# A change to a kernel

A Trainium2 kernel in Tile for eight cores. Each change is traced through the code before it is run; then its result is given, and at the end why.

## The reference

~~~python
import jax, jax.numpy as jnp
from jax import lax
import numpy as np
D_MODEL = 4096
BATCH = 1
SEQ = 256
DEPTH = 1
HEAD_DIM = 128
DILATED_GROUPS = ((128, 1), (512, 4), (2048, 16))
N_GROUPS = len(DILATED_GROUPS)
HEADS_PER_GROUP = D_MODEL // 512
N_HEADS = HEADS_PER_GROUP * N_GROUPS
QKV_WIDTH = N_HEADS * HEAD_DIM
ATTN_WIDTH = HEADS_PER_GROUP * HEAD_DIM
FOURIER_WIDTH = D_MODEL // 2
FOURIER_GROUPS = 8
FOURIER_GROUP_DIM = FOURIER_WIDTH // FOURIER_GROUPS
N_BRANCHES = 2
ROPE_THETA = 10000.0
NORM_EPS = 1e-6
NEG_INF = -1e30
IN_SPLITS = (QKV_WIDTH, QKV_WIDTH, QKV_WIDTH, ATTN_WIDTH, FOURIER_WIDTH, FOURIER_WIDTH, N_BRANCHES * D_MODEL)
IN_WIDTH = sum(IN_SPLITS)
kernel_name = "hybrid_dilated_attn_fnet_gated_block"
def rms_norm(x, gain):
    xf = x.astype(jnp.float32)
    y = xf * lax.rsqrt(jnp.mean(xf * xf, axis=-1, keepdims=True) + NORM_EPS)
    return (y * gain.astype(jnp.float32)).astype(x.dtype)
def rotary(t, positions):
    half = t.shape[-1] // 2
    inv_freq = ROPE_THETA ** (-jnp.arange(half, dtype=jnp.float32) * (2.0 / t.shape[-1]))
    ang = positions.astype(jnp.float32)[:, None] * inv_freq[None, :]
    cos = jnp.cos(ang)[None, :, None, :]
    sin = jnp.sin(ang)[None, :, None, :]
    t1, t2 = t[..., :half], t[..., half:]
    return jnp.concatenate([t1 * cos - t2 * sin, t2 * cos + t1 * sin], axis=-1)
def banded_attention(q, k, v, radius):
    n, L, h, dh = q.shape
    blk = radius
    nb = -(-L // blk)
    pad = nb * blk - L
    q = jnp.pad(q, ((0, 0), (0, pad), (0, 0), (0, 0))).reshape(n, nb, blk, h, dh)
    kv_pad = ((0, 0), (blk, pad + blk), (0, 0), (0, 0))
    k = jnp.pad(k, kv_pad).reshape(n, nb + 2, blk, h, dh)
    v = jnp.pad(v, kv_pad).reshape(n, nb + 2, blk, h, dh)
    def neighbours(t):
        return jnp.concatenate([t[:, :-2], t[:, 1:-1], t[:, 2:]], axis=2)
    kb, vb = neighbours(k), neighbours(v)
    s = jnp.einsum('nbqhd,nbkhd->nbhqk', q, kb) * (dh ** -0.5)
    qpos = jnp.arange(nb)[:, None] * blk + jnp.arange(blk)[None, :]
    kpos = (jnp.arange(nb)[:, None] - 1) * blk + jnp.arange(3 * blk)[None, :]
    rel = kpos[:, None, :] - qpos[:, :, None]
    valid = (jnp.abs(rel) <= radius) & (kpos[:, None, :] >= 0) & (kpos[:, None, :] < L)
    s = jnp.where(valid[None, :, None], s, NEG_INF)
    lse = jax.nn.logsumexp(s, axis=-1)
    p = jnp.exp(s - lse[..., None])
    o = jnp.einsum('nbhqk,nbkhd->nbqhd', p, vb).reshape(n, nb * blk, h, dh)[:, :L]
    lse = lse.transpose(0, 1, 3, 2).reshape(n, nb * blk, h)[:, :L]
    return o, lse
def dilated_attention(q, k, v, window, dilation):
    b, s, h, dh = q.shape
    sub = s // dilation
    def to_classes(t):
        return t.reshape(b, sub, dilation, h, dh).transpose(0, 2, 1, 3, 4).reshape(b * dilation, sub, h, dh)
    o, lse = banded_attention(to_classes(q), to_classes(k), to_classes(v), window // (2 * dilation))
    o = o.reshape(b, dilation, sub, h, dh).transpose(0, 2, 1, 3, 4).reshape(b, s, h, dh)
    lse = lse.reshape(b, dilation, sub, h).transpose(0, 2, 1, 3).reshape(b, s, h)
    return o, lse
def setup_float32(seed: int = 0) -> dict:
    key = jax.random.key(0)
    ks = jax.random.split(key, 9)
    f32 = jnp.float32
    x = jax.random.normal(ks[0], (BATCH, SEQ, D_MODEL), f32)
    norm_gain = 1.0 + 0.02 * jax.random.normal(ks[1], (DEPTH, D_MODEL), f32)
    w_in = jax.random.normal(ks[2], (DEPTH, D_MODEL, IN_WIDTH), f32) * D_MODEL ** -0.5
    gate_bias = 0.01 * jax.random.normal(ks[3], (DEPTH, N_BRANCHES * D_MODEL), f32)
    w_branch_attn = jax.random.normal(ks[4], (DEPTH, ATTN_WIDTH, D_MODEL), f32) * ATTN_WIDTH ** -0.5
    w_branch_fourier = jax.random.normal(ks[5], (DEPTH, FOURIER_WIDTH, D_MODEL), f32) * FOURIER_WIDTH ** -0.5
    w_out = jax.random.normal(ks[6], (DEPTH, D_MODEL, D_MODEL), f32) * D_MODEL ** -0.5
    final_norm_gain = 1.0 + 0.02 * jax.random.normal(ks[7], (D_MODEL,), f32)
    return {"x": x, "norm_gain": norm_gain, "w_in": w_in, "gate_bias": gate_bias,
            "w_branch_attn": w_branch_attn, "w_branch_fourier": w_branch_fourier,
            "w_out": w_out, "final_norm_gain": final_norm_gain}
def reference_float32(x, norm_gain, w_in, gate_bias, w_branch_attn, w_branch_fourier, w_out, final_norm_gain):
    b, s, _ = x.shape
    dtype = x.dtype
    positions = jnp.arange(s, dtype=jnp.int32)
    offsets = np.cumsum(IN_SPLITS)[:-1].tolist()
    for layer in range(DEPTH):
        h = rms_norm(x, norm_gain[layer])
        proj = h @ w_in[layer]
        q, k, v, z_attn, u_four, z_four, gates = jnp.split(proj, offsets, axis=-1)
        q = rotary(q.astype(jnp.float32).reshape(b, s, N_HEADS, HEAD_DIM), positions)
        k = rotary(k.astype(jnp.float32).reshape(b, s, N_HEADS, HEAD_DIM), positions)
        v = v.astype(jnp.float32).reshape(b, s, N_HEADS, HEAD_DIM)
        outs, lses = [], []
        for g, (window, dilation) in enumerate(DILATED_GROUPS):
            hs = slice(g * HEADS_PER_GROUP, (g + 1) * HEADS_PER_GROUP)
            o_g, lse_g = dilated_attention(q[:, :, hs], k[:, :, hs], v[:, :, hs], window, dilation)
            outs.append(o_g)
            lses.append(lse_g)
        outs = jnp.stack(outs, axis=0)
        alpha = jax.nn.softmax(jnp.stack(lses, axis=0), axis=0)
        o_attn = jnp.sum(alpha[..., None] * outs, axis=0).reshape(b, s, ATTN_WIDTH).astype(dtype)
        branch_attn = (o_attn * jax.nn.silu(z_attn)) @ w_branch_attn[layer]
        u = u_four.astype(jnp.float32).reshape(b, s, FOURIER_GROUPS, FOURIER_GROUP_DIM)
        y_four = jnp.fft.fft2(u, axes=(1, 3), norm="ortho").real.reshape(b, s, FOURIER_WIDTH).astype(dtype)
        branch_four = (y_four * jax.nn.silu(z_four)) @ w_branch_fourier[layer]
        gate_logits = gates + gate_bias[layer]
        g_attn, g_four = jnp.split(gate_logits, N_BRANCHES, axis=-1)
        mixed = jax.nn.sigmoid(g_attn) * branch_attn + jax.nn.sigmoid(g_four) * branch_four
        x = x + mixed @ w_out[layer]
    return rms_norm(x, final_norm_gain)
_drawn_inputs = setup_float32
def setup_float32(seed=0):
    import zlib
    import numpy as np
    out = dict(_drawn_inputs(seed))
    spreads = {}
    factors = {'norm_gain': 8.0, 'gate_bias': 41.931, 'final_norm_gain': 7.981}
    for name, (base, spread) in spreads.items():
        noise = np.random.default_rng([zlib.crc32(name.encode()), seed]).standard_normal(out[name].shape)
        drawn = base * np.exp(spread * noise) if base else spread * noise
        out[name] = __import__('jax').numpy.asarray(drawn.astype(out[name].dtype))
    for name, factor in factors.items():
        out[name] = (out[name] * factor).astype(out[name].dtype)
    return out
def setup_inputs():
    return {k: jnp.asarray(v).astype(jnp.bfloat16) for k, v in setup_float32(0).items()}
def reference(**inputs):
    out = reference_float32(**{k: v.astype(jnp.float32) for k, v in inputs.items()})
    return jax.tree.map(lambda v: v.astype(jnp.bfloat16), out)
~~~

## The kernel

This version passes the check below.

~~~python
import numpy as np
import ml_dtypes
import concourse.bass as bass
from concourse import mybir
from concourse.replica_groups import get_cc_xor_peer_info, get_hbm_peer
BF = mybir.dt.bfloat16
F16 = mybir.dt.float16
F32 = mybir.dt.float32
ALU = mybir.AluOpType
ACTF = mybir.ActivationFunctionType
PSUM = bass.MemoryType.PSUM
P = 128
S = 256
D = 4096
KT = D // P
WSUM = 4
CH = 2
PE = mybir.EngineType.PE
SP = mybir.EngineType.SP
DVE = mybir.EngineType.DVE
ACT = mybir.EngineType.Activation
POOL = mybir.EngineType.Pool
SCALE = 128 ** -0.5
EPS = 1e-6
GROUP = [list(range(8))]
def input_shard_spec():
    every = ("core_a", "core_b", "hbm")
    return {
        "w_branch_attn": (None, None, every),
        "w_branch_fourier": (None, None, every),
        "w_out": (None, None, every),
        "final_norm_gain": (every,),
    }
def _constants():
    pos = np.arange(S, dtype=np.float64)
    inv = 10000.0 ** (-np.arange(64) * 2.0 / 128.0)
    ang = pos[None, :] * inv[:, None]
    cos = np.concatenate([np.cos(ang), np.cos(ang)], 0)
    sin = np.concatenate([-np.sin(ang), np.sin(ang)], 0)
    rope = np.stack([cos, sin], 1)
    f = 2 * np.pi * np.outer(pos, pos) / S
    c, s = np.cos(f), np.sin(f)
    d1 = np.concatenate([c, s], 1) / 16.0
    dft = d1[0:P]
    d = pos[:, None] - pos[None, :]
    comb = np.stack([np.where(d[0:P, 0:16] % m == 0, 0.0, -1e30) for m in (4, 16)], 1)
    return {
        "rope": rope.reshape(P, 512).astype(np.float16),
        "dft": dft.astype(np.float16),
        "comb": comb.reshape(P, 32).astype(ml_dtypes.bfloat16),
    }
def kernel(tc, ins, outs):
    nc = tc.nc
    x = ins["x"][0]
    w_in = ins["w_in"][0]
    out = outs[0][0]
    const = {k: nc.inline_tensor(v, name="const_" + k) for k, v in _constants().items()}
    w_a = w_in[:, 0:6144].rearrange("(kt p) (t c) -> p kt t c", p=P, c=1024)
    w_b = w_in[:, 6144:10240].rearrange("(kt p) (t c) -> p kt t c", p=P, c=1024)
    w_uz = w_in[:, 10240:14336].rearrange("(kt p) (t c) -> p kt t c", p=P, c=2048)
    w_g = w_in[:, 14336:22528].rearrange("(kt p) (t c) -> p kt t c", p=P, c=4096)
    def rsqrt(ap):
        nc.scalar.activation(ap, ap, ACTF.Sqrt)
        nc.vector.reciprocal(ap, ap)
    def gather(dst, src):
        with tc.collective(replica_groups=GROUP, shared_outs=[dst], sems=1) as cc:
            cc.remote_dma_broadcast_einops(dst, src, remote_sem=cc.sems[0], repeat="R p f -> S p R f")
            cc.wait_inc(cc.sems[0], 16, acquire=[dst])
    with (
        tc.tile_pool(name="keep", bufs=1) as keep,
        tc.tile_pool(name="gw", bufs=3) as gpool,
        tc.tile_pool(name="work", bufs=2) as work,
        tc.tile_pool(name="ps", bufs=1, space=PSUM) as ps,
        tc.manual_schedule(engines={PE, SP, DVE, ACT}),
    ):
        def bank(b, shape, dtype=F32, name="ps"):
            return ps.tile(shape, dtype, name=f"{name}_b{b}", tag=f"{name}_b{b}", offset=2048 * b)
        gain32 = keep.tile([P, KT], F32, name="gain32")
        xh = keep.tile([P, KT, S], F16, name="xh")
        rope = keep.tile([P, 2, S], F32, name="rope")
        dft = keep.tile([P, 2, 512], F16, name="dft")
        mask = keep.tile([P, 1024], BF, name="mask")
        ident = keep.tile([P, P], F16, name="ident")
        gain_rows = keep.tile([KT, P], BF, name="gain_rows")
        gbias = gain_rows[0:8, :]
        hbias = keep.tile([P, 8], F32, name="hbias")
        fgain = keep.tile([P, 512], BF, name="fgain")
        xres = keep.tile([P, 2, 512], BF, name="xres")
        ones = keep.tile([P, P], BF, name="ones")
        rstd = keep.tile([P, 512], F32, name="rstd")
        rcol = keep.tile([P, 2], F32, name="rcol")
        rcol4 = keep.tile([P, 2], F32, name="rcol4")
        stage = keep.tile([P, 2, 5, S], F16, name="stage")
        full = keep.tile([P, 10, S], F16, name="full")
        usb = keep.tile([P, 2, S], F16, name="usb")
        silf = keep.tile([P, 512], F32, name="silf")
        sila = keep.tile([P, S], F32, name="sila")
        tg = keep.tile([P, 8, S], F32, name="tg")
        oa = keep.tile([P, S], BF, name="oa")
        yf = keep.tile([P, 512], BF, name="yf")
        oa_all = keep.tile([P, 8, S], BF, name="oa_all")
        yf_all = keep.tile([P, 8, 512], BF, name="yf_all")
        warm = work.tile([P, 512], BF, name="warm", tag="w2", bufs=5)
        xsum = keep.tile([P, 4, KT // 2, P], F16, name="xsum")
        pid = nc.sync.partition_id()
        odd = pid % 2
        pair = pid // 2
        nc.vector.memset(ident[:], 0.0)
        nc.vector.memset(warm[:], 0.0)
        nc.vector.memset(ones[:], 1.0)
        nc.gpsimd.dma_start(out=gain_rows[:], in_=ins["norm_gain"][0].rearrange("(kt p) -> kt p", p=P))
        nc.gpsimd.affine_select(
            out=ident[:], in_=ident[:], compare_op=ALU.not_equal, fill=1.0, base=0, pattern=[[-1, P]], channel_multiplier=1
        )
        wp = bank(7, [P, 512], name="warm")
        def warm_up(n):
            for i in range(n):
                nc.tensor.matmul(wp[:], lhsT=warm[:, 0:P], rhs=warm[:], start=True, stop=True)
        warm_up(5)
        gp = bank(6, [P, KT], name="gain")
        nc.tensor.matmul(gp[:], lhsT=gain_rows[:], rhs=ident[0:KT, 0:KT], start=True, stop=True)
        nc.vector.tensor_copy(gain32[:], gp[:])
        warm_up(2)
        gw = []
        def load_gate_unit(u):
            g = gpool.tile([P, KT, S], BF, name="gw", tag="gw")
            gw.append(g)
            for q in (0, 4, 1, 5, 2, 3, 6, 7) if u < 2 else range(8):
                nc.sync.dma_start(
                    out=g[:, q * 4:(q + 1) * 4, :],
                    in_=w_b[:, q * 4:(q + 1) * 4, bass.ds(odd * 2 + 1, 1), bass.ds(pair * S, S)].rearrange("p k t c -> p (k t) c") if u == 0
                    else w_uz[:, q * 4:(q + 1) * 4, 1, bass.ds(pid * S, S)] if u == 1
                    else w_g[:, q * 4:(q + 1) * 4, (u - 2) // 2, bass.ds(pid * 512 + (u - 2) % 2 * S, S)],
                )
        with (
            tc.tile_pool(name="w1", bufs=6) as w1pool,
            tc.tile_pool(name="xt", bufs=3) as xtpool,
        ):
            acc = xtpool.tile([P, 1024], F32, name="acc", bufs=1)
            rope16 = xtpool.tile([P, 2, S], F16, name="rope16", bufs=1)
            parts2 = xtpool.tile([P, 2, S], BF, name="parts2", bufs=1)
            pb = {b: bank(b, [P, 512], name="p1") for b in (0, 1, 2, 3, 5)}
            ssb = None
            comb = xtpool.tile([P, 32], BF, name="comb", bufs=1)
            jx = xtpool.tile([P, 1], BF, name="jx", bufs=1)
            def load_x(c, lo, hi, xt):
                nc.scalar.dma_start(out=xt[:, lo:hi, :], in_=x[:, (c * 4 + lo) * P:(c * 4 + hi) * P], transpose=True)
            def scale_x(c, xt):
                for j in range(4):
                    kt = c * 4 + j
                    nc.vector.tensor_scalar(
                        out=xh[:, kt, :], in0=xt[:, j, :], scalar1=gain32[:, kt:kt + 1], scalar2=None, op0=ALU.mult
                    )
                if c >= 4:
                    lo, hi = xh[:, (c - 4) * 4:(c - 3) * 4, :], xh[:, c * 4:(c + 1) * 4, :]
                    sums4 = [xsum[:, i, (c - 4) * 4:(c - 3) * 4, :] for i in range(4)]
                    for i, a, b in (
                        (0, lo[:, :, P:S], lo[:, :, 0:P]), (1, hi[:, :, P:S], sums4[0]),
                        (2, hi[:, :, P:S], lo[:, :, P:S]), (3, hi[:, :, 0:P], sums4[1]),
                    ):
                        nc.vector.tensor_tensor(out=sums4[i], in0=a, in1=b, op=ALU.subtract)
            def square_x(c, xt):
                sq = xtpool.tile([P, 1024], F32, name="sq", bufs=2)
                nc.scalar.activation(sq[:], xt[:].rearrange("p a b -> p (a b)"), ACTF.Square)
                if c == 0:
                    nc.gpsimd.tensor_copy(acc[:], sq[:])
                elif c == 7:
                    for n in (512, 256):
                        for a in (acc, sq):
                            nc.vector.tensor_tensor(out=a[:, 0:n], in0=a[:, 0:n], in1=a[:, n:2 * n], op=ALU.add)
                    nc.vector.tensor_tensor(out=acc[:, 0:256], in0=acc[:, 0:256], in1=sq[:, 0:256], op=ALU.add)
                else:
                    nc.gpsimd.tensor_tensor(out=acc[:], in0=acc[:], in1=sq[:], op=ALU.add)
            def use_x(c, xt):
                scale_x(c, xt)
                square_x(c, xt)
            xts = {}
            def fetch_x(c):
                xts[c] = xtpool.tile([P, 4, S], BF, name="xt")
                load_x(c, 0, 4, xts[c])
            def stats():
                ssb = bank(7, [P, 512], name="ss")
                nc.vector.tensor_copy(parts2[:, 0, :], acc[:, 0:256])
                nc.vector.tensor_tensor(out=parts2[:, 1, :], in0=acc[:, 0:256], in1=parts2[:, 0, :], op=ALU.subtract)
                for i in range(2):
                    nc.tensor.matmul(ssb[:, 0:256], lhsT=ones[:], rhs=parts2[:, i, :], start=i == 0, stop=i == 1, skip_group_check=True)
                for t in range(2):
                    for i in range(2):
                        nc.tensor.matmul(
                            ssb[:, 256 + t:257 + t], lhsT=parts2[:, i, t * P:(t + 1) * P], rhs=ones[:, 0:1],
                            start=False, stop=i == 1, skip_group_check=True,
                        )
                nc.vector.tensor_scalar(out=rstd[:, 0:256], in0=ssb[:, 0:256], scalar1=1.0 / D, scalar2=EPS, op0=ALU.mult, op1=ALU.add)
                nc.vector.tensor_scalar(out=rcol[:], in0=ssb[:, 256:258], scalar1=1.0 / D, scalar2=EPS, op0=ALU.mult, op1=ALU.add)
                rsqrt(rstd[:, 0:256])
                rsqrt(rcol[:])
                nc.vector.tensor_scalar(out=rcol4[:], in0=rcol[:], scalar1=0.25, scalar2=None, op0=ALU.mult)
                nc.vector.tensor_copy(rstd[:, 256:512], rstd[:, 0:256])
                for i in range(2):
                    nc.vector.tensor_tensor(out=rope[:, i, :], in0=rope16[:, i, :], in1=rstd[:, 0:256], op=ALU.mult)
            for c in range(KT // CH):
                if c == 0:
                    xts[0] = xtpool.tile([P, 4, S], BF, name="xt")
                    load_x(0, 0, 2, xts[0])
                    load_x(0, 2, 4, xts[0])
                    use_x(0, xts[0])
                elif c % 2 == 1 and 5 <= c <= 13:
                    use_x((c + 1) // 2, xts[(c + 1) // 2])
                    if c <= 11:
                        fetch_x((c + 3) // 2)
                w1 = w1pool.tile([P, CH, 1280], BF, name="w1")
                for j in range(CH):
                    kt = c * CH + j
                    nc.sync.dma_start(
                        out=w1[:, j, 0:768].rearrange("p (t c) -> p t c", c=S), in_=w_a[:, kt, bass.ds(odd * 3, 3), bass.ds(pair * S, S)]
                    )
                    if j == 0:
                        nc.sync.dma_start(
                            out=w1[:, :, 768:1024],
                            in_=w_b[:, kt:kt + CH, bass.ds(odd * 2, 1), bass.ds(pair * S, S)].rearrange("p k t c -> p (k t) c"),
                        )
                        nc.sync.dma_start(out=w1[:, :, 1024:1280], in_=w_uz[:, kt:kt + CH, 0, bass.ds(pid * S, S)])
                if c in (1, 3):
                    n = (c + 1) // 2
                    nc.scalar.copy(jx[:], w_last[:, 1, 0:1] if c == 1 else w_last[:, 1, 1024:1025])
                    if c == 1:
                        xts[n] = xtpool.tile([P, 4, S], BF, name="xt")
                        load_x(n, 0, 2, xts[n])
                        nc.scalar.copy(jx[:], w1[:, 1, 0:1])
                        load_x(n, 2, 4, xts[n])
                        scale_x(n, xts[n])
                    else:
                        fetch_x(n)
                        square_x(1, xts[1])
                        use_x(n, xts[n])
                if c == 4:
                    nc.scalar.copy(jx[:], w1[:, 0, 1024:1025])
                    fetch_x(3)
                w_last = w1
                if c == 12:
                    nc.sync.dma_start(out=comb[:], in_=const["comb"][:])
                    nc.gpsimd.tensor_copy(
                        mask[:, 512:1024].rearrange("p (g a b) -> p g a b", g=2, b=16),
                        comb[:].rearrange("p (g a b) -> p g a b", g=2, a=1).broadcast_to([P, 2, 16, 16]),
                    )
                    band = mask[:, 0:512].rearrange("p (t s) -> p t s", t=2)
                    nc.gpsimd.memset(band, 0.0)
                    for sign in (1, -1):
                        nc.gpsimd.affine_select(
                            out=band, in_=band, compare_op=ALU.is_ge, fill=-1e30, base=64,
                            pattern=[[sign * P, 2], [-sign, S]], channel_multiplier=sign,
                        )
                    nc.sync.dma_start(out=rope16[:], in_=const["rope"][:].rearrange("p (a b) -> p a b", a=2))
                for j in range(CH):
                    kt = c * CH + j
                    first, last = kt == 0, kt == KT - 1
                    for t in range(8):
                        off = t * P
                        b = t // 2
                        nc.tensor.matmul(
                            pb[b][:, (t % 2) * S:(t % 2 + 1) * S], lhsT=w1[:, j, off:off + P], rhs=xh[:, kt, :],
                            start=first and t % 2 == 0, stop=last and t % 2 == 1, skip_group_check=True,
                        )
                        if kt == 29 and t == 0:
                            stats()
                    for t in range(2):
                        nc.tensor.matmul(
                            pb[5][:, t * S:(t + 1) * S], lhsT=xh[:, kt, t * P:(t + 1) * P], rhs=w1[:, j, 1024:1280],
                            start=first and t == 0, stop=last and t == 1, skip_group_check=True,
                        )
            load_gate_unit(0)
            load_gate_unit(1)
            nc.sync.dma_start(out=dft[:, 0, :], in_=const["dft"][:])
            for t in range(2):
                nc.sync.dma_start(
                    out=gain_rows[t * 4:(t + 1) * 4, :],
                    in_=ins["gate_bias"][0].rearrange("(t c) -> t c", t=2)[t, bass.ds(pid * 512, 512)].rearrange("(m p) -> m p", p=P),
                )
        flat = stage[:].rearrange("p t b s -> p (t b s)")
        pt = flat[:, 0:6 * S].rearrange("p (j s) -> p j s", j=6)
        vtok = flat[:, 6 * S:9 * S].rearrange("p (j s) -> p j s", j=6)
        with tc.tile_pool(name="wb", bufs=1) as wb:
            w_bf = wb.tile([P, 16, 512], BF, name="w_bf")
            w_ba = wb.tile([P, 8, 512], BF, name="w_ba")
            w_o = [wb.tile([P, 16, 512], BF, name="w_o0")]
            for u in range(2, 6):
                load_gate_unit(u)
            for t in range(2):
                nc.sync.dma_start(out=xres[:, t, :], in_=x[t * P:(t + 1) * P, bass.ds(pid * 512, 512)])
            nc.sync.dma_start(out=fgain[:], in_=ins["final_norm_gain"][:].partition_broadcast(P))
            mix_all = gpool.tile([P, 2, 8, 512], BF, name="mix_all", tag="gw")
            def load(dst, src, c0):
                for c in range(0, dst.shape[1], 2):
                    nc.sync.dma_start(out=dst[:, c:c + 2, :], in_=src.rearrange("(kt p) n -> p kt n", p=P)[:, c0 + c:c0 + c + 2, :])
            load(w_bf, ins["w_branch_fourier"][0], 0)
            load(w_ba, ins["w_branch_attn"][0], 0)
            load(w_o[0], ins["w_out"][0], 0)
            H = KT // 2
            wsum = {}
            wsum[0, 0], wsum[0, 1], wsum[0, 2] = (
                ap.rearrange("p a b -> p (a b)").bitcast(F16).rearrange("p (k c) -> p k c", c=P)
                for ap in (yf_all[:, 0:4, :], yf_all[:, 4:8, :], tg[:, 0:4, :])
            )
            def weight_sum(u, i, half=None):
                g = gw[u]
                a11, a12, a21, a22 = g[:, 0:H, 0:P], g[:, H:KT, 0:P], g[:, 0:H, P:S], g[:, H:KT, P:S]
                if i == 3:
                    for eng, k0, k1 in {0: ((nc.vector, 0, H),), 1: ((nc.gpsimd, 0, H // 2), (nc.vector, H // 2, H))}.get(u, ((nc.gpsimd, 0, H),)):
                        eng.tensor_tensor(out=a21[:, k0:k1], in0=a11[:, k0:k1], in1=a21[:, k0:k1], op=ALU.subtract)
                    return
                if u > 0 and half != 1:
                    wsum[u, i] = wb.tile([P, H, P], F16, name="wsum", tag="wsum", bufs=WSUM)[:]
                t = wsum[u, i]
                x0, x1, op = (
                    (a21, a22, ALU.add), (wsum.get((u, 0)), a11, ALU.subtract), (a12, wsum.get((u, 1)), ALU.subtract),
                )[i]
                part = slice(0, H) if half is None else slice(half * H // 2, (half + 1) * H // 2)
                nc.vector.tensor_tensor(out=t[:, part], in0=x0[:, part], in1=x1[:, part], op=op)
            ready = []
            def gate_sums():
                u, px, py = ready.pop(0)
                e = work.tile([P, 4, P], F32, name="e", tag="w2", bufs=5)
                if u == 0:
                    gn = None
                    quarter = [stage[:, i // 2, 4, i % 2 * P:(i % 2 + 1) * P] for i in range(4)]
                else:
                    gn = silf if u == 1 else work.tile([P, 512], F32, name="gn", tag="w2", bufs=5)
                    quarter = [gn[:, i * P:(i + 1) * P] for i in range(4)]
                nc.scalar.copy(e[:, 0, :], px[:, 0, :])
                for o, i0, i1 in (
                    (e[:, 1, :], e[:, 0, :], px[:, 1, :]), (quarter[0], e[:, 0, :], py[:, 0, :]),
                    (e[:, 2, :], e[:, 1, :], px[:, 2, :]), (e[:, 3, :], e[:, 1, :], py[:, 1, :]),
                    (quarter[1], e[:, 2, :], px[:, 3, :]), (quarter[3], e[:, 2, :], py[:, 1, :]),
                    (quarter[2], e[:, 3, :], py[:, 2, :]),
                ):
                    nc.vector.tensor_tensor(out=o, in0=i0, in1=i1, op=ALU.add)
                if u > 0:
                    nc.vector.tensor_tensor(out=gn[:], in0=gn[:], in1=rstd[:], op=ALU.mult)
                return u, gn
            def gate_out(u, gn):
                for m in range(2):
                    mm = 2 * (u - 2) + m
                    nc.scalar.activation(tg[:, mm, :], gn[:, m * S:(m + 1) * S], ACTF.Tanh, bias=hbias[:, mm:mm + 1], scale=0.5)
            def gate_steps():
                for u in range(6):
                    g = gw[u]
                    px = bank((6, 5, 6, 5, 6, 1)[u], [P, 4, P], name=f"g{u}x")
                    py = bank((7, 4, 7, 4, 7, 3)[u], [P, 3, P], name=f"g{u}y")
                    a11, a12, a21, a22 = g[:, 0:H, 0:P], g[:, H:KT, 0:P], g[:, 0:H, P:S], g[:, H:KT, P:S]
                    products = (
                        (px, 0, a11, xh[:, 0:H, 0:P]), (py, 0, a12, xh[:, H:KT, 0:P]), (py, 2, a22, xsum[:, 3]),
                        (px, 2, (u, 0), xsum[:, 0]), (px, 1, (u, 1), xsum[:, 1]), (px, 3, (u, 2), xh[:, H:KT, P:S]),
                        (py, 1, a21, xsum[:, 2]),
                    )
                    order = [(n, range(q * 4, q * 4 + 4)) for n in range(7) for q in range(4)]
                    if u < 2:
                        order = [order[i] for i in (0, 1, 4, 5, 8, 9, 2, 3, 6, 10, 7, 11)] + order[12:]
                    for n, kts in order:
                        acc_bank, slot, w, xs = products[n]
                        w = wsum[w] if isinstance(w, tuple) else w
                        for kt in kts:
                            nc.tensor.matmul(
                                acc_bank[:, slot, :], lhsT=w[:, kt, :], rhs=xs[:, kt, :],
                                start=n < 2 and kt == 0, stop=n >= 5 and kt == H - 1, skip_group_check=True,
                            )
                            if n == 6 and kt == H - 1:
                                ready.append((u, px, py))
                            if kt % 4 == 3:
                                yield
            steps = gate_steps()
            def gates(n):
                for _ in range(n):
                    next(steps, None)
            def two(ap):
                return ap.rearrange("p (a b) -> p a b", a=2)
            turned = []
            def rotary_in(b):
                sw = work.tile([P, 512], F32, name="sw", tag="w2", bufs=5)
                t1 = work.tile([P, 512], F32, name="t1", tag="w2", bufs=5)
                nc.scalar.copy(sw[0:64, :], pb[b][64:128, :])
                nc.scalar.copy(sw[64:128, :], pb[b][0:64, :])
                nc.vector.tensor_tensor(out=two(t1[:]), in0=two(pb[b][:]), in1=rope[:, 0:1, :].broadcast_to([P, 2, S]), op=ALU.mult)
                nc.gpsimd.tensor_tensor(out=two(sw[:]), in0=two(sw[:]), in1=rope[:, 1:2, :].broadcast_to([P, 2, S]), op=ALU.mult)
                turned.append((b, sw, t1))
            def rotary_out():
                b, sw, t1 = turned.pop(0)
                nc.vector.tensor_tensor(out=stage[:, :, b, :], in0=two(t1[:]), in1=two(sw[:]), op=ALU.add)
            for i in range(3):
                weight_sum(0, i, 0)
            gates(4)
            rotary_in(0)
            for t in range(2):
                nc.scalar.activation(usb[:, t, :], pb[5][:, t * S:(t + 1) * S], ACTF.Copy, scale=rcol[:, t:t + 1])
            for i in range(3):
                weight_sum(0, i, 1)
            weight_sum(0, 3)
            rotary_in(1)
            rotary_out()
            rotary_in(2)
            rotary_out()
            for half in range(2):
                for i in range(3):
                    weight_sum(1, i, half)
            weight_sum(1, 3)
            rotary_out()
            nc.scalar.copy(stage[:, :, 3, :], two(pb[3][:]))
            for odd_k, sign in ((0, 1.0), (1, -1.0)):
                nc.scalar.activation(dft[:, 1, odd_k:512:2], dft[:, 0, odd_k:512:2], ACTF.Copy, scale=sign)
            gates(24)
            gate_sums()
            with tc.collective(replica_groups=GROUP, shared_outs=[full[:]], sems=1, alternate_barrier_sems=True) as cc:
                for arm in tc.SwitchCoreId([POOL], n=128):
                    me = arm.logical % 2
                    peer = get_hbm_peer(arm.pa)
                    mine = full[:, me * 5:me * 5 + 5, :]
                    cc.remote_dma(
                        mine, stage[:, 1 - me, :, :], remote_sem=cc.sems[0],
                        pid=peer.peer_pid, routing_id=peer.peer_routing_id, dma_engine_mask=peer.peer_dma_mask & 0x00FF,
                    )
                    cc.remote_dma(
                        mine, stage[:, me, :, :], remote_sem=cc.sems[0],
                        pid=arm.pa.pnc, routing_id=arm.pa.rid, dma_engine_mask=0xFF00,
                    )
                cc.wait_inc(cc.sems[0], 16, acquire=[full[:]])
            gates(16)
            weight_sum(2, 0)
            weight_sum(2, 3)
            gates(8)
            weight_sum(2, 1)
            weight_sum(2, 2)
            gates(4)
            gate_sums()
            gates(14)
            gb = bank(3, [P, 8], name="gb")
            nc.tensor.matmul(gb[:], lhsT=gbias, rhs=ident[0:8, 0:8], start=True, stop=True)
            pq = work.tile([P, 2, S], F16, name="pq", bufs=1)
            for ct in range(2):
                fp = bank((0, 1)[ct], [P, S], name="fp")
                for st in range(2):
                    for k0, k1, d0 in ((0, 129, 0), (129, 256, S + 1)):
                        nc.tensor.matmul(
                            fp[:, k0:k1], lhsT=usb[:, st, ct * P:(ct + 1) * P], rhs=dft[:, st, d0:d0 + k1 - k0],
                            start=st == 0 and k0 == 0, stop=st == 1 and k0 > 0, skip_group_check=True,
                        )
                nc.scalar.activation(pq[:, ct, :], fp[:], ACTF.Copy, scale=0.25)
            th = work.tile([P, 512], F32, name="th", tag="w2", bufs=5)
            nc.scalar.activation(th[:], silf[:], ACTF.Tanh, scale=0.5)
            nc.vector.scalar_tensor_tensor(out=silf[:], in0=th[:], scalar=1.0, in1=silf[:], op0=ALU.add, op1=ALU.mult)
            weight_sum(3, 0)
            weight_sum(3, 3)
            gates(8)
            yt = bank(2, [P, 2, S], name="yt")
            for c2 in range(2):
                for h, (k0, k1) in enumerate(((0, 129), (129, 256))):
                    for ct in range(2):
                        nc.tensor.matmul(
                            yt[:, c2, k0:k1], lhsT=dft[:, ct, h * S + c2 * P:h * S + (c2 + 1) * P], rhs=pq[:, ct, k0:k1],
                            start=c2 == 0 and h == 0 and ct == 0, stop=c2 == 1 and h == 1 and ct == 1, skip_group_check=True,
                        )
            even = work.tile([P, 2, S], F32, name="even", tag="w2", bufs=5)
            full_y = work.tile([P, 2, S], F32, name="full_y", tag="w2", bufs=5)
            nc.scalar.copy(even[:, :, 0:129], yt[:, :, 0:129])
            nc.scalar.copy(full_y[:, :, 0:129:128], yt[:, :, 0:129:128])
            nc.vector.tensor_tensor(out=full_y[:, :, 1:128], in0=even[:, :, 1:128], in1=yt[:, :, 129:256], op=ALU.subtract)
            nc.vector.tensor_tensor(out=full_y[:, :, 255:128:-1], in0=even[:, :, 1:128], in1=yt[:, :, 129:256], op=ALU.add)
            nc.vector.tensor_tensor(out=yf[:], in0=full_y[:].rearrange("p a b -> p (a b)"), in1=silf[:], op=ALU.mult)
            gather(yf_all[:], yf[:])
            nc.vector.tensor_scalar(out=hbias[:], in0=gb[:], scalar1=0.5, scalar2=None, op0=ALU.mult)
            weight_sum(3, 1)
            weight_sum(3, 2)
            gates(8)
            unit1 = gate_sums()
            weight_sum(4, 0)
            weight_sum(4, 3)
            gates(18)
            vt = bank(3, [P, 6, P], F16, name="vt")
            for g in range(3):
                for t in range(2):
                    nc.tensor.transpose(vt[:, g * 2 + t, :], full[:, (3, 4, 8)[g], t * P:(t + 1) * P], ident[:])
            for t in range(2):
                by_half = [v.rearrange("p (g t) c -> p t g c", t=2)[:, t] for v in (vtok, vt[:])]
                nc.scalar.activation(by_half[0], by_half[1], ACTF.Copy, scale=rcol4[:, t:t + 1])
            scs = []
            for t in range(2):
                if t == 1:
                    gates(6)
                sc = bank((0, 2)[t], [P, 768], name="sc")
                for g in range(3):
                    nc.tensor.matmul(
                        sc[:, g * S:(g + 1) * S], lhsT=full[:, g, t * P:(t + 1) * P], rhs=full[:, 5 + g, :],
                        start=g != 1, stop=g != 0, skip_group_check=True,
                    )
                scs.append(sc)
            pns = []
            for t in range(2):
                sm = work.tile([P, 768], F32, name="sm", tag="w3", bufs=2)
                mx = work.tile([P, 4], F32, name="mx")
                pn = work.tile([P, 768], F16, name="pn")
                nc.vector.tensor_tensor_reduce(
                    out=sm[:, 0:S], in0=scs[t][:, 0:S], in1=mask[:, t * S:(t + 1) * S], scale=1.0, scalar=-3e38,
                    op0=ALU.add, op1=ALU.max, accum_out=mx[:, 3:4],
                )
                nc.vector.tensor_tensor_reduce(
                    out=sm[:, S:768], in0=scs[t][:, S:768], in1=mask[:, 512:1024],
                    scale=1.0, scalar=mx[:, 3:4], op0=ALU.add, op1=ALU.max, accum_out=mx[:, 0:1],
                )
                nc.vector.tensor_scalar(out=mx[:, 1:2], in0=mx[:, 0:1], scalar1=-SCALE, scalar2=None, op0=ALU.mult)
                nc.scalar.activation(sm[:], sm[:], ACTF.Exp, bias=mx[:, 1:2], scale=SCALE, accum_out=mx[:, 2:3])
                weight_sum(4, 1 + t)
                nc.vector.reciprocal(mx[:, 3:4], mx[:, 2:3])
                nc.scalar.activation(pn[:], sm[:], ACTF.Copy, scale=mx[:, 3:4])
                pns.append(pn)
            th2 = work.tile([P, 512], F32, name="th2", tag="w2", bufs=5)
            nc.vector.tensor_tensor(out=th2[:, 256:512], in0=full[:, 9, :], in1=rstd[:, 0:256], op=ALU.mult)
            nc.scalar.activation(th2[:, 0:256], th2[:, 256:512], ACTF.Tanh, scale=0.5)
            gates(10)
            unit2 = gate_sums()
            nc.vector.scalar_tensor_tensor(out=sila[:], in0=th2[:, 0:256], scalar=1.0, in1=th2[:, 256:512], op0=ALU.add, op1=ALU.mult)
            with tc.collective(replica_groups=GROUP, shared_outs=[oa_all[:], mix_all[:]], sems=3) as cc:
                def send(dst, src, n):
                    cc.remote_dma_broadcast_einops(dst, src, remote_sem=cc.sems[n], repeat="R p f -> S p R f")
                def arrive(dst, n):
                    cc.wait_inc(cc.sems[n], 16, acquire=[dst])
                w_o.append(gpool.tile([P, 16, 512], BF, name="w_o1", tag="gw"))
                for i in (0, 3, 1, 2):
                    weight_sum(5, i)
                gates(12)
                for t in range(2):
                    tr = bank((0, 2)[t], [P, 6, P], F16, name="tr")
                    for j in range(6):
                        nc.tensor.transpose(tr[:, j, :], pns[t][:, j * P:(j + 1) * P], ident[:])
                    nc.scalar.copy(pt[:, :, t * P:(t + 1) * P], tr[:])
                    gates(6)
                gate_out(*unit1)
                gate_out(*unit2)
                ot = bank(0, [P, S], name="ot")
                for j in range(6):
                    nc.tensor.matmul(ot[:], lhsT=vtok[:, j, :], rhs=pt[:, j, :], start=j == 0, stop=j == 5)
                nc.vector.tensor_tensor(out=oa[:], in0=ot[:], in1=sila[:], op=ALU.mult)
                send(oa_all[:], oa[:], 0)
                arrive(oa_all[:], 0)
                gates(8)
                gate_out(*gate_sums())
                gates(4 * KT)
                gate_out(*gate_sums())
                for h in range(2):
                    hs = slice(h * P, (h + 1) * P)
                    pa = [bank(b, [P, 2, P], name="pa") for b in ((0, 5), (2, 1))[h]]
                    pf = bank((6, 7)[h], [P, 4, P], name="pf")
                    for kt in range(16):
                        for m in range(4):
                            nc.tensor.matmul(
                                pf[:, m, :], lhsT=w_bf[:, kt, m * P:(m + 1) * P],
                                rhs=yf_all[:, kt // 2, (kt % 2) * S + h * P:(kt % 2) * S + (h + 1) * P],
                                start=kt == 0 and m == 0, stop=kt == 15 and m == 3, skip_group_check=True,
                            )
                    m1 = work.tile([P, 4, P], F32, name="m1", tag="w2", bufs=5)
                    mix = keep.tile([P, 4, P], BF, name=f"mix{h}")
                    nc.vector.scalar_tensor_tensor(out=m1[:], in0=tg[:, 4:8, hs], scalar=1.0, in1=pf[:], op0=ALU.add, op1=ALU.mult)
                    for n in range(2):
                        ms = slice(2 * n, 2 * n + 2)
                        for kt in range(8):
                            for m in range(2):
                                nc.tensor.matmul(
                                    pa[n][:, m, :], lhsT=w_ba[:, kt, (2 * n + m) * P:(2 * n + m + 1) * P], rhs=oa_all[:, kt, hs],
                                    start=kt == 0 and m == 0, stop=kt == 7 and m == 1, skip_group_check=True,
                                )
                        m2 = work.tile([P, 2, P], F32, name="m2", tag="w2", bufs=5)
                        nc.vector.scalar_tensor_tensor(out=m2[:], in0=tg[:, ms, hs], scalar=1.0, in1=pa[n][:], op0=ALU.add, op1=ALU.mult)
                        nc.vector.tensor_tensor(out=mix[:, ms], in0=m1[:, ms], in1=m2[:], op=ALU.add)
                    send(mix_all[:, h], mix[:].rearrange("p a b -> p (a b)"), 1 + h)
                    if h == 0:
                        nc.gpsimd.tensor_scalar(out=w_o[1][:, :, 0:1], in0=mix[:, 3, 0:16].rearrange("p (a b) -> p a b", b=1), scalar1=0.0, scalar2=None, op0=ALU.mult)
                        load(w_o[1], ins["w_out"][0], 16)
                    arrive(mix_all[:, h], 1 + h)
            CUTS = ((0, 256), (256, 384), (384, 512))
            def project(b, h, c0, c1, residual=False):
                po = bank(b, [P, c1 - c0], name="po")
                if residual:
                    nc.tensor.matmul(po[:], lhsT=ident[:], rhs=xres[:, h, c0:c1], start=True, stop=False)
                for kt in range(KT):
                    nc.tensor.matmul(
                        po[:], lhsT=mix_all[:, h, kt // 4, (kt % 4) * P:(kt % 4 + 1) * P], rhs=w_o[kt // 16][:, kt % 16, c0:c1],
                        start=kt == 0 and not residual, stop=kt == KT - 1,
                    )
                return po
            def columns(po, h, c0, c1, ss, residual=False):
                n = c1 - c0
                ys = keep.tile([P, n], BF, name=f"ys{h}_{c0}")
                jk = work.tile([P, 512], F32, name="jk", tag="w2", bufs=5)
                y = po[:]
                if not residual:
                    yr = work.tile([P, 512], F32, name="yr", tag="w2", bufs=5)
                    y = yr[:, 0:n]
                    nc.vector.tensor_tensor(out=y, in0=po[:], in1=xres[:, h, c0:c1], op=ALU.add)
                nc.vector.tensor_tensor(out=ys[:], in0=y, in1=fgain[:, c0:c1], op=ALU.mult)
                nc.scalar.activation(jk[:, 0:n], y, ACTF.Square, accum_out=ss)
                return ys
            def deliver(sent, ss, k, y_all, sums):
                with tc.collective(replica_groups=GROUP, shared_outs=[y_all, sums], sems=1, alternate_barrier_sems=True) as cc:
                    for arm in tc.SwitchCoreId([POOL], n=128):
                        rank = arm.logical % 8
                        first = get_cc_xor_peer_info(arm.logical, rank)
                        sends = [(y_all[:, rank, c0:c1], ys[:]) for ys, c0, c1 in sent] + [(sums[:, rank * k:(rank + 1) * k], ss[:])]
                        for dst, src in sends:
                            cc.remote_dma(
                                dst, src, remote_sem=cc.sems[0],
                                pid=first.peer_pid, routing_id=first.peer_routing_id, dma_engine_mask=first.peer_dma_mask,
                            )
                        if rank == 0:
                            cc.wait_inc(cc.sems[0], (k + 1) * (4 * 16 + 4 * 8), acquire=[y_all, sums])
            def norm(h, sums):
                tot = keep.tile([P, 2], F32, name=f"tot{h}")
                nc.vector.reduce_sum(tot[:, 0:1], sums, axis=mybir.AxisListType.X)
                nc.scalar.activation(tot[:, 1:2], tot[:, 0:1], ACTF.Abs_reciprocal_sqrt, bias=eps, scale=1.0 / D)
                return tot
            def store(h, tot, y_all, pieces):
                flat = y_all.rearrange("p a b -> p (a b)")
                for c0, c1 in pieces:
                    y = flat[:, c0:c1]
                    nc.vector.tensor_scalar(out=y, in0=y, scalar1=tot[:, 1:2], scalar2=None, op0=ALU.mult)
                    nc.sync.dma_start(out=out[h * P:(h + 1) * P, c0:c1], in_=y)
            rank = nc.partition_id()
            eps = keep.tile([P, 2], F32, name="eps")
            nc.vector.memset(eps[:], EPS)
            nc.scalar.activation(eps[:, 1:2], eps[:, 0:1], ACTF.Abs_reciprocal_sqrt)
            eps = eps[:, 0:1]
            sums = [keep.tile([P, 8 * (1, len(CUTS))[h]], F32, name=f"sums{h}") for h in range(2)]
            y_both = gpool.tile([P, 2, 8, 512], BF, name="y_both", tag="gw")
            y_first, y_second = y_both[:, 0], y_both[:, 1]
            ss = [keep.tile([P, k], F32, name=f"ss{h}") for h, k in enumerate((1, len(CUTS)))]
            sent = [(columns(project(4, 0, 0, 512), 0, 0, 512, ss[0][:]), 0, 512)]
            deliver(sent, ss[0], 1, y_first, sums[0][:])
            parts = [(project((5, 3, 6, 7)[i], 1, c0, c1, residual=c1 == 512), c0, c1) for i, (c0, c1) in enumerate(CUTS)]
            sent = []
            for i, (po, c0, c1) in enumerate(parts):
                sent.append((columns(po, 1, c0, c1, ss[1][:, i:i + 1], residual=c1 == 512), c0, c1))
                if i == 0:
                    with tc.If(rank == 0):
                        tot = norm(0, sums[0][:])
                        store(0, tot, y_first, ((0, 512), (512, 1536)))
            deliver(sent, ss[1], len(CUTS), y_second, sums[1][:])
            with tc.If(rank == 0):
                store(0, tot, y_first, ((1536, 2560), (2560, 4096)))
                store(1, norm(1, sums[1][:]), y_second, ((0, 592), (592, 1536), (1536, 2560), (2560, 4096)))
~~~

## The check

Each version is built for the chip and then run in the instruction-level simulator with its race detector on. The run must end, and the outputs must be finite and agree with the reference within bounds. A version can fail by a data race, a semaphore race, a deadlock, NaN or inf, wrong values, a read of memory that it has not written, or a refusal by the build. The simulator fills memory that was never written with NaN and refuses most reads of bytes that still belong to an earlier tile. Tile gives a tile its slot at its first write; tiles of one tag take their slots in the order in which the code first writes them, while other ready work may be reordered; a deadlock over slots is found when the kernel is built.

## Change 1, to the kernel above

~~~diff
--- before.py
+++ after.py
@@ -305,7 +305,7 @@
                 g = gw[u]
                 a11, a12, a21, a22 = g[:, 0:H, 0:P], g[:, H:KT, 0:P], g[:, 0:H, P:S], g[:, H:KT, P:S]
                 if i == 3:
-                    for eng, k0, k1 in {0: ((nc.vector, 0, H),), 1: ((nc.gpsimd, 0, H // 2), (nc.vector, H // 2, H))}.get(u, ((nc.gpsimd, 0, H),)):
+                    for eng, k0, k1 in {0: ((nc.gpsimd, (half or 0) * H // 2, ((half or 0) + 1) * H // 2),), 1: ((nc.gpsimd, 0, H // 2), (nc.vector, H // 2, H))}.get(u, ((nc.gpsimd, 0, H),)):
                         eng.tensor_tensor(out=a21[:, k0:k1], in0=a11[:, k0:k1], in1=a21[:, k0:k1], op=ALU.subtract)
                     return
                 if u > 0 and half != 1:
@@ -387,20 +387,23 @@
                 nc.vector.tensor_tensor(out=stage[:, :, b, :], in0=two(t1[:]), in1=two(sw[:]), op=ALU.add)
             for i in range(3):
                 weight_sum(0, i, 0)
+            weight_sum(0, 3, 0)
             gates(4)
-            rotary_in(0)
             for t in range(2):
                 nc.scalar.activation(usb[:, t, :], pb[5][:, t * S:(t + 1) * S], ACTF.Copy, scale=rcol[:, t:t + 1])
             for i in range(3):
                 weight_sum(0, i, 1)
-            weight_sum(0, 3)
+                if i == 0:
+                    weight_sum(0, 3, 1)
+                    rotary_in(0)
             rotary_in(1)
             rotary_out()
             rotary_in(2)
             rotary_out()
             for half in range(2):
-                for i in range(3):
+                for i in range(2):
                     weight_sum(1, i, half)
+            weight_sum(1, 2)
             weight_sum(1, 3)
             rotary_out()
             nc.scalar.copy(stage[:, :, 3, :], two(pb[3][:]))
~~~

### Trace

1. Hunks.
   - `weight_sum` with `i == 3`: for u = 0 the in-place subtract on `a21` moves from `nc.vector` over k 0..16 to `nc.gpsimd` over a half chosen by `half`. It touches `gw[0]`.
   - `weight_sum(0, 3, 0)` is added before `gates(4)`.
   - `rotary_in(0)` moves past the `usb` copies. It touches `pb[0]`, `rope` and tag `w2`.
   - `weight_sum(0, 3, 1)` goes into the half-1 loop after i = 0, and the whole call goes away.
   - For u = 1 the half loop covers only i = 0, 1, and `weight_sum(1, 2)` follows in one piece. It touches tag `wsum`.

2. Slice arithmetic, with H = 16. `(half or 0) * H // 2` gives 0 for half 0 and 8 for half 1; the end `((half or 0) + 1) * H // 2` gives 8 and 16. The two calls cover 0..8 and 8..16, with no gap or overlap. The dictionary is also built for u = 1..5 with `half` None, which yields a harmless 0..8 entry that `.get(u, ...)` does not select. `H` is set before any call.

3. Is `a21` overwritten while the original is still needed? Its original value is read only by i = 0, `(a21, a22, ALU.add)`. Half 0: `weight_sum(0, 0, 0)` reads k 0..8 before `weight_sum(0, 3, 0)` writes k 0..8. Half 1: the `if i == 0` sits after `weight_sum(0, i, 1)`, so k 8..16 are summed first. Items i = 1 and i = 2 read `wsum[0,0]`, `a11`, `a12` and `wsum[0,1]`, never `a21`. The Vector read and Pool write are on different engines, but the accesses go through the tile `gw[0]`, so Tile places the write-after-read wait.

4. Do the matmuls find the changed `a21`? Product 6 is `(py, 1, a21, xsum[:, 2])`. For u = 0 the order list has 28 steps, and product 6 takes steps 24 to 27. `gates(4)` runs products 0 and 1 on `a11` and `a12`, first two quarters each. The remaining 24 come from `gates(24)`, traced after both Pool writes. The read therefore follows both halves.

5. Data arrival: half 0 needs `a11`, `a21` at kt 0..8 and `a22` at 16..24, chunks 0, 1, 4, 5. The list for u < 2 starts `(0, 4, 1, 5, ...)`, so the half-0 work needs no later chunk. Half 1 needs 2, 3, 6, 7, all issued earlier in the trace.

6. Operands: GpSimd gets two BF16 SBUF inputs and a BF16 SBUF output of shape [128, 8, 128]. The Trainium skill says GpSimd cannot touch PSUM; none is involved. Units 2 to 5 already perform this operation on Pool at full width. The output equals the second input element for element, so the in-place write is aligned with its read.

7. `rotary_in(0)` moved: is `pb[0]` still intact? Bank 0 is next taken by `fp`, traced much later, after `gates(14)`. `gates(4)` uses banks 6 and 7. `rope` was written in `stats()`. `turned` gets its entry for b = 0 before `rotary_in(1)` and the first `rotary_out()`, so pops still come as 0, 1, 2.

8. Could the `w2` slots lock? The first-write order is unchanged: `warm`, then sw and t1 for b = 0, 1, 2. Five slots hold `warm` and four tiles; sw for b = 2 takes `warm`'s slot, and t1 for b = 2 takes one freed by the first `rotary_out()`, traced before it. That `rotary_out()` waits for Pool's sw product. Could Pool be stuck first behind the `a21` subtracts? They wait only for DMAs and `weight_sum(0, 0, *)`, both earlier on Vector than the `rotary_out()`. No cycle closes.

9. Unit 1: `wsum[1,2]` was allocated under half 0; now `half` None satisfies `half != 1`, so it is allocated and written whole, 0..16. Half 0 creates `wsum[1,0]` and `wsum[1,1]`, half 1 refills them, and `(1,2)` reads the completed `(1,1)`. The tag still sees (1,0), (1,1), (1,2), (2,0) in that order with `WSUM = 4`. `weight_sum(1, 3)` comes after both halves of `(1,0)`, so the original `a21` of unit 1 has been used. Products look up `wsum[w]` in `gates(16)`, traced later.

10. Weighing: the riskiest new access is Pool's overwrite of `a21` k 8..16 inside the half loop. It is closed by its place after `weight_sum(0, i, 1)` at i = 0, and by the other items not reading `a21`. Values are the same as before, slot orders are kept, and no new wait closes a loop. The forecast is a pass.

Verdict before the run: it passes the check (chance of passing: 93 in 100).

### Result

The version passed the check.

## Why change 1 passed

A near version gave wrong values:

~~~text
AssertionError: relative error 8.397157e-01 > 2e-2
assert 0.839715671853856 < 0.02
~~~

From that version to this one:

~~~diff
--- before.py
+++ after.py
@@ -306,5 +306,5 @@
                 a11, a12, a21, a22 = g[:, 0:H, 0:P], g[:, H:KT, 0:P], g[:, 0:H, P:S], g[:, H:KT, P:S]
                 if i == 3:
-                    for eng, k0, k1 in {0: ((nc.gpsimd, 0, H // 2), (nc.gpsimd, H // 2, H)), 1: ((nc.gpsimd, 0, H // 2), (nc.vector, H // 2, H))}.get(u, ((nc.gpsimd, 0, H),)):
+                    for eng, k0, k1 in {0: ((nc.gpsimd, (half or 0) * H // 2, ((half or 0) + 1) * H // 2),), 1: ((nc.gpsimd, 0, H // 2), (nc.vector, H // 2, H))}.get(u, ((nc.gpsimd, 0, H),)):
                         eng.tensor_tensor(out=a21[:, k0:k1], in0=a11[:, k0:k1], in1=a21[:, k0:k1], op=ALU.subtract)
                     return
@@ -388,11 +388,13 @@
             for i in range(3):
                 weight_sum(0, i, 0)
-            weight_sum(0, 3)
+            weight_sum(0, 3, 0)
             gates(4)
-            rotary_in(0)
             for t in range(2):
                 nc.scalar.activation(usb[:, t, :], pb[5][:, t * S:(t + 1) * S], ACTF.Copy, scale=rcol[:, t:t + 1])
             for i in range(3):
                 weight_sum(0, i, 1)
+                if i == 0:
+                    weight_sum(0, 3, 1)
+                    rotary_in(0)
             rotary_in(1)
             rotary_out()
~~~

The place most open to breakage is the in-place subtract on `a21` of unit 0. The item i = 0, `(a21, a22, ALU.add)`, needs the original `a21`, while `weight_sum(0, 3, ...)` replaces it with `a11 - a21`.

Half 0 of that sum reads k 0 to 8 before `weight_sum(0, 3, 0)` writes k 0 to 8. For half 1, the line `if i == 0:` puts `weight_sum(0, 3, 1)` after `weight_sum(0, 0, 1)`, so k 8 to 16 are also read first. The bounds `(half or 0) * H // 2` keep each overwrite inside its own half. Items 1 and 2 do not read `a21`, and product 6, which needs the changed tile, is issued in `gates(24)`.

The near version called `weight_sum(0, 3)` right after half 0 and overwrote all of k 0 to 16. `weight_sum(0, 0, 1)` then added `a11 - a21` to `a22` for k 8 to 16, and items 1 and 2 inherited the error. Tile orders accesses as traced, so no race appeared, only `relative error 8.397157e-01`. The deciding rule comes from the code: an in-place update must follow every read of the old value. In the starting kernel the call stood after both halves.

On a chip. No chip run of this version is shown, and a pass in the simulator leaves that open.

The trace in hindsight. The forecast was right. Step 3 decided it: it checked both halves of the read of `a21` against the overwrite, which is where the near version failed.

Step 9 is partly false. It says "Products look up `wsum[w]` in `gates(16)`". Unit 1 has 28 steps, and `gates(16)` covers steps 0 to 15, which reach only `(1, 0)`; `(1, 1)` and `(1, 2)` are looked up in the following `gates(8)`. All of these come after the sums, so its conclusion stands.

The pass settles the slot question of step 8 and the ordering across Vector and Pool for the simulator. No step rested on left-out lines.

To carry over. When an in-place update is moved earlier or split into parts, check for each slice that every read of the old value is traced before the overwrite of that same slice; automatic waits preserve the traced order, wrong or right.
